# A change to a kernel

A Trainium2 kernel in raw Bass. Each change is traced through the code before it is run; then its result is given, and at the end why.

## The inputs

From the reference program:

~~~python
D_MODEL = 1024
BATCH = 1
SEQ = 256
DEPTH = 2
CHUNK = 64
EPS = 1e-6
ROPE_BASE = 10000.0
RET_HEADS = 4
RET_DIM = 128
RET_VDIM = 128
ATT_HEADS = 8
ATT_DIM = 64
ATT_LEFT_CHUNKS = 8
REL_CLIP = 128
REL_SIZE = CHUNK - 1 + REL_CLIP + 1
SB_HEADS = 16
SB_DIM = 64
SB_BLOCK = 128
N_EXPERTS = 16
N_GROUPS = 4
TOP_K = 2
D_EXPERT = 512
N_EVEN = (DEPTH + 1) // 2
N_ODD = DEPTH // 2
RET_W = RET_HEADS * RET_DIM
RET_VW = RET_HEADS * RET_VDIM
ATT_W = ATT_HEADS * ATT_DIM
EVEN_IN = 2 * RET_W + 2 * RET_VW + 3 * ATT_W
EVEN_MIX = RET_VW + ATT_W
EVEN_SPLITS = (RET_W, 2 * RET_W, 2 * RET_W + RET_VW, 2 * RET_W + 2 * RET_VW,
               2 * RET_W + 2 * RET_VW + ATT_W, 2 * RET_W + 2 * RET_VW + 2 * ATT_W)
SB_W = SB_HEADS * SB_DIM
ODD_IN = 3 * SB_W
HEAD_DIM = 64
ROPE_DIM = HEAD_DIM // 4
ROPE_THETA = 500000.0
Q_BLOCK = 128
FOX_HEADS = D_MODEL // (2 * HEAD_DIM)
NSA_HEADS = D_MODEL // (2 * HEAD_DIM)
NSA_KV_GROUPS = 2
NSA_HPG = NSA_HEADS // NSA_KV_GROUPS
def setup_inputs(seed=0):
    out = dict(first_inputs(seed))
    for name, value in second_inputs(seed + 1).items():
        if name != "x":
            out[name + "_2"] = value
    return out
def setup_inputs(seed=0):
    import zlib
    import numpy as np
    out = dict(_drawn_inputs(seed))
    spreads = {}
    factors = {'att_q_norm_g': 8.0,
     'att_k_norm_g': 3.837,
     'ev_cmp_pos_k_2': 29.431,
     'ev_cmp_pos_v_2': 4.089,
     'od_lambda_2': 8.0,
     'od_subln_g_2': 64.0,
     'att_rel_bias': 3.241}
    for name, (base, spread) in spreads.items():
        noise = np.random.default_rng([zlib.crc32(name.encode()), seed]).standard_normal(out[name].shape)
        drawn = base * np.exp(spread * noise) if base else spread * noise
        out[name] = __import__('jax').numpy.asarray(drawn.astype(out[name].dtype))
    for name, factor in factors.items():
        out[name] = (out[name] * factor).astype(out[name].dtype)
    return out
~~~

## The kernel

This version passes the check below. Parts that the changes do not touch are left out, as marked.

~~~python
import concourse.bass as bass
from concourse import mybir
from contextlib import ExitStack
import numpy as np
F32 = mybir.dt.float32
F32R = mybir.dt.float32r
I32 = mybir.dt.int32
ALU = mybir.AluOpType
ACT = mybir.ActivationFunctionType
AX = mybir.AxisListType
S, D = 256, 1024
TB = S // 128
KD = D // 128
CHUNK = 64
RET_HEADS, RET_DIM = 4, 128
ATT_HEADS = 8
HD = 64
# ... lines 18 to 22 left out
SLOTS = 128
# ... lines 24 to 26 left out
NEG = -1.0e30
# ... lines 28 to 40 left out
    def __init__(self, sem, at=0):
        self.sem, self.at, self.n = sem, at, 0
    def up(self):
        self.n += 1
        return self.sem, 1
# ... lines 46 to 49 left out
        self.tiles, self.chunks, self.turns, self.splits = [], [], {}, []
# ... lines 51 to 81 left out
    def turn(self, name, items):
        self.turns[name] = (self.n_turns, items)
        self.n_turns += items
def make_plan():
# ... lines 86 to 125 left out
    for j in range(2):
# ... lines 127 to 133 stand in the diff
        group("odd_in", "act", then=mem if j == 1 else lambda: None)
        ada(1 <= j <= ADA_ODD)
# ... lines 136 to 142 stand in the diff
            st["cmp"] = p.tiles_of(2, split=False)
        group("ev_in", "act", min(512, EV_IN - 512 * j))
    p.turn("b0sparse", 8)
    p.turn("b0forget", 8)
    proj("ev_out", D, "dve")
# ... lines 148 to 160 left out
def build(nc, a, out):
    plan, st = make_plan()
    tiles, chunks, turns = plan.tiles, plan.chunks, plan.turns
    ctx = ExitStack()
    with ctx:
# ... lines 166 to 171 left out
        def sem(name):
            return ctx.enter_context(nc.semaphore(name))
# ... lines 174 to 177 left out
        X = sb("x_state", [128, TB, D])
        NB = sb("normed", [128, TB, D])
        PR = sb("projected", [128, TB * EVEN_IN])
        QK = sb("qk_features", [128, 16, S])
        AUX = sb("aux", [128, 3072])
# ... lines 183 to 187 left out
        CS = sb("constants", [128, a["consts"].shape[1]])
        GM = sb("feature_gains", [128, 12, KD])
        MOD = sb("modulation", [128, 2, 48])
        SCL = sb("gain_times_scale", [128, 4, KD])
        ABF = sb("ada_bias_features", [128, 2, 48])
        CF = sb("c_features", [128, KD])
# ... lines 194 to 198 left out
        SCR = sb("scratch", [128, 8, 384])
        ST = sb("small", [128, 320])
        VAR = sb("variance", [128, 32])
        ROOT = sb("root", [128, 32])
        RSD = sb("reciprocal_root", [128, 32])
        SS = sb("square_sums", [128, 8])
        PART = sb("partial_variance", [128, 4])
        EPS_ = sb("epsilon", [128, 1])
        WARM = sb("unused_results", [128, 40])
        KEY = sb("slot_key", [128, TB])
        CMB = sb("combine", [128, TB, PER_GROUP])
        FINI = sb("finisher", [128, TB])
# ... lines 211 to 220 left out
        ident, ones = CS[:, 0:128], CS[:, 256:384]
        before = CS[:, 128:256]
        strict = CS[:, 128:512]
        upto = CS[:, 512:640]
        after = CS[:, 640:768]
# ... lines 226 to 237 left out
        bias = AUX[:, :].rearrange("p (h n) -> p h n", h=ATT_HEADS)
        HT = QK[:, 0:8, :]
# ... lines 240 to 244 left out
        HH, HL = [PARTS[:, 2048 * i:2048 * (i + 1)].rearrange("p (k n) -> p k n", k=KD) for i in range(2)]
        ACC = [GB[:, 2, 512 * i:512 * (i + 1)] for i in range(2)]
        SCRF = SCR[:, :, :].rearrange("p a n -> p (a n)")
        PS = ctx.enter_context(nc.psum_tensor("banks", [128, 8, 512], F32))
        B = [PS[:, i, :] for i in range(8)]
# ... lines 250 to 269 left out
        turned = sem("transposed")
        turn_taken = [sem("transposed_taken_by_act"), sem("transposed_taken_by_dve")]
# ... lines 272 to 275 left out
        vec_done, act_done = sem("vec_done"), sem("act_done")
# ... lines 277 to 282 stand in the diff
        values_ready, out_high, out_split = sem("weighted_values"), sem("attention_out_high"), sem("attention_out_split")
# ... lines 284 to 299 stand in the diff
        scales_ready, gains_loaded, b1_mixed = sem("scales_ready"), sem("gains_loaded"), sem("b1_mixed")
        ask_act, told_act = sem("asked_of_act"), sem("done_by_act")
        plan_ready = sem("routing_ready")
        router_ready = sem("router_products")
# ... lines 304 to 326 left out
        rows_high, rows_by_vector = sem("token_rows_high"), sem("token_rows_by_vector")
# ... lines 328 to 333 left out
        CHOSEN = PRR[:, 4096:4352].rearrange("p (t n) -> p t n", t=TB)
        SEL = CHOSEN.bitcast(F32)
        SLOT_ROWS = PR[:, 5640:6664]
        BACK = PRR[:, 4352:5632]
        WSL = PR[:, 5632:5636]
        RWG = PR[:, 6664:6792].rearrange("p (k n) -> p k n", k=KD)
# ... lines 340 to 392 left out
        PCT = TAIL[:, 926:1182]
# ... lines 394 to 641 left out
        def _(eng):
# ... lines 643 to 666 left out
            def stay_busy(bank, count):
                for _ in range(count):
                    eng.matmul(B[bank][:, :], FILL[:, :], FILL[:, :].unsqueeze(1).to_broadcast([128, 4, 128]),
                               start=True, stop=True, skip_group_check=True)
            def turn(name, source, busy=()):
                first, items = turns[name]
                for i in range(items):
                    x = first + i
                    if i >= 4 and busy:
                        stay_busy(4, busy[i - 4])
                    if x >= 4:
                        eng.wait_ge(turn_taken[x % 2], (x - 4) // 2 + 1)
                    for tb in range(TB):
                        mm = eng.transpose(B[x % 4][:, tb * 128:(tb + 1) * 128], source(i, tb), ident)
                    mm.then_inc(*trn.up())
# ... lines 682 to 780 left out
            def project(name, width=lambda j: 512, between=lambda j: None, fresh=None, halfway=lambda j: None, state=None):
                for j, (ts, qs) in enumerate(st[name]):
                    if j == 0 and state is not None:
                        group_of_state(ts, qs, width(j), state)
                    else:
                        group(ts, qs, width(j), None if j else fresh, lambda: halfway(j))
                    between(j)
            def ada_part(j, i, bank):
                if j in IN_SPLITS:
                    n = IN_SPLITS.index(j)
                    if i == 0:
                        eng.wait_ge(chunk_loaded[n], 16 + 32)
                    w = (IN_HIGH, IN_LOW)[i][:, (len(st["even_in"]) * 2 - 3 + n) % SPLITS, :]
                else:
                    t = st["ada"][j][i]
                    loaded(t)
                    w = slot(t)
                w = w.rearrange("p (k n) -> p k n", k=4)
                for k in range(4):
                    mm = eng.matmul(B[bank][32 * k:32 * (k + 1), :], CF[:, 4 * i + k:4 * i + k + 1].to_broadcast([128, 32]),
                                    w[:, k, :], start=i == 0, stop=i == 1, skip_group_check=True)
                mm.then_inc(ada_used, 1)
            def ada_parts(j, bank):
                for i in range(2):
                    ada_part(j, i, bank)
# ... lines 806 to 909 left out
            def differences(P):
# ... lines 911 to 923 left out
                for t in range(ATT_HEADS + 2):
# ... lines 925 to 936 left out
                    if t >= 2:
# ... lines 938 to 943 left out
# ... lines 944 to 955 stand in the diff
                    eng.transpose(B[3][:, tb * 128:(tb + 1) * 128], SEL[:, tb, :], ident)
# ... lines 957 to 960 left out
            def turn_rows(G):
                for h in range(2):
                    eng.wait_ge(rows_taken, G * 2 + (h + 1))
# ... lines 964 to 1061 left out
            def fed(tb, h):
                return x_ready, 17 + 2 * tb + h
            def after_experts(l):
                return lambda tb, h: (x_ready, 4 * l + 3 + tb) if h else (moe["added"], 2 * l + tb + 1)
            def shift_products(l):
# ... lines 1067 to 1113 stand in the diff
                combine_weights()
                stay_busy(0, 6)
# ... lines 1116 to 1146 left out
            ada_part(3, 1, 5)
# ... lines 1148 to 1150 left out
            turn_normed("a0h1")
# ... lines 1152 to 1163 stand in the diff
                eng.matmul(b[:, 256:384], kT[:, 128:256], qT[:, 128:256], start=True, stop=True)\
# ... lines 1165 to 1174 left out
            def in_even(j):
                if j in (2, 3, 5):
# ... lines 1177 to 1183 stand in the diff
                    eng.wait_ge(a0_normed, 1)
# ... lines 1185 to 1196 stand in the diff
            eng.wait_ge(copied["act"], chunks[st["even_in"][5][1][1]]["done"])
            ada_parts(8, 6)
# ... lines 1199 to 1220 left out
            def within_out(j):
                if j == 0:
                    eng.wait_ge(out_split, PAIR_OUTS["a0"])
                    ada_parts(14, 0)
# ... lines 1225 to 1230 stand in the diff
            mem_steps(16, [half_of(B[5], i, 512) for i in range(2)])
# ... lines 1232 to 1257 left out
            for t in range(STICKS + 2):
# ... lines 1259 to 1270 left out
                if t >= 2:
# ... lines 1272 to 1277 left out
                    for e in range(2):
                        h, rows = 2 * (t - 2) + e, slice(HD * e, HD * (e + 1))
                        v = [P1[:, jb, 2048 + HD * h:2048 + HD * (h + 1)] for jb in range(TB)]
                        eng.matmul(B[6][rows, 0:256], v[0], A[:, e, 0:256], start=True, stop=False)
                        mm = eng.matmul(B[6][rows, 128:256], v[1], A[:, e, 256:384], start=False, stop=True)
                    mm.then_inc(stick_valued, 1)
                if t in (2, 4, 6, 8):
                    modulate(19 + t // 2, 7, 19 + t // 2)
# ... lines 1286 to 1292 stand in the diff
            HC = ST[:, 0:60]
            def sparse_source(i, tb):
# ... lines 1295 to 1301 stand in the diff
                    eng.wait_ge(cmp_dve, 1)
                    for i, t in enumerate(st["cmp"]):
                        loaded(t)
                        w1 = slot(t).rearrange("p (k n) -> p k n", k=16)
                        for k in range(16):
                            strip = slice(32 * (k % 4), 32 * (k % 4) + 32)
                            mm = eng.matmul(B[2 + i][strip, 0:128], XS[i][:, k, :], w1[:, k, :], start=k < 4, stop=k >= 12,
                                            skip_group_check=True)
# ... lines 1310 to 1459 left out
            feed_forward(0)
# ... lines 1461 to 1467 stand in the diff
            turns_taken("b1k")
            eng.wait_ge(copied["act"], chunks[st["od_in"][-1][1][-1]]["done"])
            differences(P3)
            stay_busy(4, 12)
# ... lines 1472 to 1479 left out
        def _(eng):
# ... lines 1481 to 1548 left out
            def take_project(name, dst, end=len(plan.splits), first=lambda j: None, then=lambda j: None, by=lambda i: 1.0):
                for j, (ts, qs) in enumerate(st[name]):
                    last = min(end, tiles[ts[1]]["split"] + 3)
                    splits(last)
                    first(j)
                    take_chunks(qs, lambda i: dst(j, i), by)
                    then(j)
            sq, warmed = [0], [0]
            def warm(function):
                warmed[0] += 1
                eng.activation(WARM[:, warmed[0] - 1:warmed[0]], EPS_[:, :], function)
            def square(dst, src, at):
                sq[0] += 1
                eng.activation(dst, src, ACT.Square, accum_out=SS[:, at:at + 1]).then_inc(squares, 1)
# ... lines 1563 to 1569 left out
            def norm_x(n):
                warm(ACT.Sqrt)
                for tb in range(TB):
                    if n:
                        eng.wait_ge(x_ready, 2 * n - 1 + tb)
                    elif tb == 0:
                        eng.wait_ge(x_loaded, 16)
                    square(NB[:, tb, :], X[:, tb, :], tb)
                    if n:
                        eng.wait_ge(squares, sq[0])
                        eng.activation(ROOT[:, tb:tb + 1], SS[:, tb:tb + 1], ACT.Sqrt, scale=1.0 / D, bias=EPS_[:, :])\
                           .then_inc(root_ready, 1)
# ... lines 1582 to 1600 stand in the diff
                eng.wait_ge(squares, sq[0])
                eng.activation(ROOT[:, to:to + 1], SS[:, sums:sums + 1], ACT.Sqrt, scale=1.0 / D,
                               bias=PART[:, part:part + 1]).then_inc(root_ready, 1)
            def norm_rows(places, only=range(4)):
                seen = set()
# ... lines 1606 to 1636 left out
            def await_ask():
                asked[0] += 1
                eng.wait_ge(ask_act, asked[0])
# ... lines 1640 to 1710 left out
            def experts_pass(m, P, G, l, y, used_at, high_at, exact):
# ... lines 1712 to 1752 left out
                if not exact:
                    for h in range(2):
                        eng.wait_ge(xg_taken, (G + 1) * 8 - 4 * l + 4 * h)
# ... lines 1756 to 1758 left out
                for h in range(2):
                    ins = eng.activation(y_high(y, h), B[h][:, :], ACT.Copy)
                ins.then_inc(m["y_high"], 1)
# ... lines 1762 to 1776 stand in the diff
                eng.wait_ge(xg_taken, 36 * l + 4)
                high_gathered(0)
                eng.wait_ge(rows_by_vector, 6 * l + 6)
# ... lines 1780 to 1798 left out
            def copy_ada(j, bank):
                eng.wait_ge(ada_used, 2 * (STRIPS.index(j) + 1))
                eng.activation(ACC[j % 2], B[bank][:, :], ACT.Copy).then_inc(ada_copied, 1)
# ... lines 1802 to 1821 left out
            eng.wait_ge(squares, sq[0])
            take_root(SS, TB, D)
# ... lines 1824 to 1826 left out
# ... lines 1827 to 1835 stand in the diff
# ... lines 1836 to 1838 left out
                for tb, q in enumerate(qs):
# ... lines 1840 to 1872 left out
            copy_ada(9, 6)
            attention(Pairs("a0", P0), HIGH_AHEAD["a0"], in_a0)
# ... lines 1875 to 1881 stand in the diff
# ... lines 1882 to 1885 left out
            take_project("odd_in", lambda j, tb: P1[:, tb, j * 512:(j + 1) * 512],
# ... lines 1887 to 1889 left out
            for t in range(STICKS + 3):
                if t < STICKS:
# ... lines 1892 to 1895 left out
                    eng.activation(g, g, ACT.Exp, scale=-1.0).then_inc(*done.up())
                    eng.wait_ge(*done.now())
                    eng.activation(g, g, ACT.Ln, bias=1.0).then_inc(stick_log, 1)
# ... lines 1899 to 1903 left out
                if 2 <= t < STICKS + 2:
                    eng.wait_ge(stick_valued, t - 1)
# ... lines 1906 to 1912 stand in the diff
# ... lines 1913 to 1917 left out
            for j, (ts, qs) in enumerate(st["ev_in"]):
                lo = 512 * EV_ORDER[j]
                splits(first_split + (4, 6, 8, 10, 11, 12)[j])
                if j == 4:
                    eng.wait_ge(gates_summed, 1)
# ... lines 1923 to 2049 left out
        def _(eng):
            vec = Count(vec_done)
            V = eng.tensor_tensor
# ... lines 2053 to 2110 left out
            def norm_x():
                sqn[0] += TB
                for tb in range(TB):
# ... lines 2114 to 2117 left out
                    ins = eng.tensor_scalar(NB[:, tb, :], X[:, tb, :], RSD[:, tb:tb + 1], None, ALU.mult)
                ins.then_inc(normed, 1)
            def norm_and_take_raw(l):
                sqn[0] += TB
                for tb in range(TB):
                    roots[0] += 1
                    eng.wait_ge(root_ready, roots[0])
                    eng.reciprocal(RSD[:, tb:tb + 1], ROOT[:, tb:tb + 1]).then_inc(*vec.up())
# ... lines 2126 to 2144 stand in the diff
                eng.wait_ge(rows_high, 2 * l + tb + 1)
                V(NL[tb], NB[:, tb, :], NH[tb].bitcast(F32), ALU.subtract).then_inc(rows_by_vector, 1)
            def project(name, end=len(plan.splits), between=lambda j: None, before=lambda j: None):
                for j, (ts, _) in enumerate(st[name]):
                    before(j)
                    splits(min(end, tiles[ts[1]]["split"] + 3))
                    between(j)
            def add_projected(name, gate, end=len(plan.splits), ahead=lambda j: None, behind=lambda j: None):
# ... lines 2153 to 2158 stand in the diff
                        tmp = PR[:, (q % 4) * 512:(q % 4 + 1) * 512]
# ... lines 2160 to 2166 stand in the diff
                for k in steps:
                    parts[0] += 1
                    eng.wait_ge(features_high, parts[0])
                    if gain is None:
                        ins = V(HL[:, k, :], B[first + k % 4][:, 0:S], HH[:, k, :].bitcast(F32), ALU.subtract)
                    else:
                        ins = eng.scalar_tensor_tensor(out=HL[:, k, :], in0=B[first + k % 4][:, 0:S], scalar=gain(k),
                                                       in1=HH[:, k, :].bitcast(F32), op0=ALU.mult, op1=ALU.subtract)
                    ins.then_inc(features_split, 1)
# ... lines 2176 to 2180 left out
            def part_of(sums, part):
                eng.tensor_scalar(PART[:, part:part + 1], SS[:, sums:sums + 1], 1.0 / D, EPS, ALU.mult, ALU.add)\
                   .then_inc(var_ready, 1)
# ... lines 2184 to 2352 left out
            def copy_ada(j, bank):
                eng.wait_ge(ada_used, 2 * (STRIPS.index(j) + 1))
                eng.tensor_copy(ACC[j % 2], B[bank][:, :]).then_inc(ada_copied, 1)
# ... lines 2356 to 2395 left out
            def route(l):
# ... lines 2397 to 2425 left out
                hot = ST[:, 256:264].rearrange("p (t g) -> p t g", t=TB)
                V(hot, mark, wide(gid.unsqueeze(2), 128, TB, GROUPS), ALU.is_equal).then_inc(groups_chosen, 1)
                base, rest = ST[:, 232:234], ST[:, 234:236]
                eng.tensor_scalar(base, gid, 8.0, float(SLOTS), ALU.add, ALU.mult).then_inc(*vec.up())
                settle()
                eng.tensor_scalar(rest, base, -1.0, float(SLOTS * (GROUPS - 1)), ALU.mult, ALU.add).then_inc(*vec.up())
                G = [SCR[:, tb, 0:64].rearrange("p (g j i) -> p g j i", g=4, j=4) for tb in range(TB)]
                E = [SCR[:, 2 + tb, 0:64].rearrange("p (g j i) -> p g j i", g=4, j=4) for tb in range(TB)]
                other = [wide(v4(sel)[:, tb].unsqueeze(2), 128, 4, 4, 4) for tb in range(TB)]
# ... lines 2435 to 2443 stand in the diff
                eng.tensor_reduce(pos, rk, AX.X, ALU.add).then_inc(*vec.up())
                settle()
                late, slot_in = ST[:, 230:232], ST[:, 236:238]
                eng.scalar_tensor_tensor(out=late, in0=pos, scalar=float(SLOTS), in1=rest, op0=ALU.is_ge, op1=ALU.mult)\
                   .then_inc(*vec.up())
                V(slot_in, pos, base, ALU.add).then_inc(*vec.up())
                settle()
# ... lines 2451 to 2458 stand in the diff
                settle()
                eng.tensor_reduce(ST[:, 222:223], tot, AX.X, ALU.add).then_inc(*vec.up())
                V(ST[:, 224:228], tot, iota4, ALU.mult).then_inc(*vec.up())
                for tb in range(TB):
                    V(G[tb], G[tb], E[tb], ALU.add).then_inc(*vec.up())
                settle()
                eng.tensor_reduce(ST[:, 223:224], ST[:, 224:228], AX.X, ALU.add).then_inc(*vec.up())
# ... lines 2466 to 2559 left out
            def add_scattered(m, l, n0, last, parts=range(4)):
                for c in parts:
# ... lines 2562 to 2567 left out
                    xs = X[:, tb, h * 512:(h + 1) * 512]
# ... lines 2569 to 2575 stand in the diff
                    ada_take(15, 6, 260)
# ... lines 2577 to 2620 left out
            def in_even(j):
# ... lines 2622 to 2627 left out
                if j == 2:
                    eng.wait_ge(copied["act"], chunks[st["even_in"][1][1][1]]["done"])
                    eng.wait_ge(late_loaded, LATE)
                    tmp = [NB[:, i // 2, (i % 2) * 512:(i % 2 + 1) * 512].rearrange("p (h n) -> p h n", h=8) for i in range(4)]
# ... lines 2632 to 2638 stand in the diff
                        for tb in range(TB):
                            to = 16 * tb + 8 * x
                            ins = eng.tensor_reduce(VAR[:, to:to + 8], a0_squares(tb, 2 + x).rearrange("p (h n) -> p h n", h=8),
                                                    AX.X, ALU.add)
                    ins.then_inc(var_ready, 1)
# ... lines 2644 to 2767 left out
            T = [NB[:, i // 2, (i % 2) * 512:(i % 2 + 1) * 512] for i in range(4)]
# ... lines 2769 to 2778 left out
            def in_ev(j):
# ... lines 2780 to 2789 left out
                if j == 2:
# ... lines 2791 to 2802 left out
                    for at in (0, 64):
# ... lines 2804 to 2810 stand in the diff
                    eng.wait_ge(cmp_pe, 1)
# ... lines 2812 to 2979 left out
            def in_od(j):
                if j == 1:
                    await_act()
                    V(LAM, VAR[:, 31:32], VAR[:, 30:31], ALU.subtract).then_inc(*vec.up())
                    lam_init = 0.8 - 0.6 * float(np.exp(-0.3))
# ... lines 2985 to 2988 left out
# ... lines 2989 to 3000 stand in the diff
            project("od_in", tiles[st["od_in"][-1][0][1]]["split"] + 2, in_od)
            differences()
            root(16)
            nb = NB[:, :, :].rearrange("p t (h n) -> p t h n", n=128)
# ... lines 3005 to 3015 left out
        def _(eng):
# ... lines 3017 to 3023 left out
# ... lines 3024 to 3030 stand in the diff
                ins = eng.memset(bias[0:CHUNK, :, at:at + CHUNK], NEG)
            ins.then_inc(bias_masked, 1)
            eng.wait_ge(x_ready, 4)
            eng.dma_start(GB[:, 0:2, :], a["gate_bias"][2:4].partition_broadcast(128)).then_inc(gates_loaded, 16)
            eng.wait_ge(x_ready, 8)
            for dst, src in ((negsel[0:HD], a["negsel"]), (negsel[HD:128], a["negsel"])):
                eng.dma_start(dst, src).then_inc(aux_loaded, 16)
            for l in range(2):
                eng.wait_ge(x_ready, 8 + 12 * l)
# ... lines 3040 to 3087 left out
    lead, (rows, columns) = w.shape[:-2], w.shape[-2:]
    blocks, steps = columns // width, rows // (256 * tiles)
    w = w.reshape(lead + (tiles, 2, steps, 128, blocks, width))
    at = len(lead)
# ... lines 3092 to 3115 left out
    rows = [g("norm1_g")[0], g("norm2_g")[0], g("norm1_g")[1], g("norm2_g")[1]]
# ... lines 3117 to 3127 left out
    at = np.clip(np.arange(S)[:, None] - np.arange(S)[None, :], -(CHUNK - 1), 128) + CHUNK - 1
# ... lines 3129 to 3145 left out
~~~

## The check

Each version is built for the chip and then run in the instruction-level simulator with its race detector on. The run must end, and the outputs must be finite and agree with the reference within bounds. A version can fail by a data race, a semaphore race, a deadlock, NaN or inf, wrong values, a read of memory that it has not written, or a refusal by the build. The simulator fills memory that was never written with NaN and refuses most reads of bytes that still belong to an earlier tile.

## Change 1, to the kernel above

~~~diff
--- before.py
+++ after.py
@@ -127,7 +127,7 @@
         ada(j)
         group("even_out", "dve")
     ada(ADA_OUT - 1)
-    p.turn("a0raw", 4)
+    p.turn("a0raw", 2)
     experts(0)
     p.turn("a1h1", KD)
     for j in range(6):
@@ -136,7 +136,7 @@
     p.turn("a1qk", 16)
     ada(ADA_A1)
     proj("odd_out", D, "dve")
-    p.turn("a1raw", 4)
+    p.turn("a1raw", 2)
     experts(1)
     for j in EV_ORDER:
         if j == EV_ORDER[-1]:
@@ -277,6 +277,7 @@
         squares = sem("squares_summed")
         var_ready, root_ready, normed = sem("variance_ready"), sem("root_ready"), sem("normed")
         x_ready, consts_made = sem("x_ready"), sem("constants_made")
+        x_half = sem("x_first_halves")
         scores_ready, shifted, probs_ready = sem("scores_ready"), sem("scores_shifted"), sem("probs_ready")
         probs_scaled, probs_turned = sem("probs_scaled"), sem("probs_transposed")
         probs_copied = [sem("probs_copied_by_act"), sem("probs_copied_by_dve")]
@@ -284,16 +285,16 @@
         diff_scores, diff_shifted, diff_probs = sem("diff_scores"), sem("diff_shifted"), sem("diff_probs")
         diff_joined, diff_turned, diff_copied = sem("diff_joined"), sem("diff_transposed"), sem("diff_copied")
         diff_values, diff_out, diff_squares = sem("diff_values"), sem("diff_out"), sem("diff_squares")
-        a0_rotated, a0_mixed, bias_masked = sem("a0_rotated"), sem("a0_mixed"), sem("bias_masked")
+        heads_rotated, a0_mixed, bias_masked = sem("heads_rotated"), sem("a0_mixed"), sem("bias_masked")
         a0_squared, a0_normed = sem("a0_heads_squared"), sem("a0_heads_normed")
-        a0_turned, a0_taken = sem("a0_pairs_transposed"), sem("a0_pairs_taken")
+        pieces_turned, pieces_taken = sem("pieces_transposed"), sem("pieces_taken")
         ret_scores, ret_decayed = sem("retention_scores"), sem("retention_decayed")
         ret_values, ret_squared = sem("retention_values"), sem("retention_squared")
         EPS_MADE, FILL_MADE, STICK_MADE = 1, 2, 3
         stick_scored, stick_log = sem("stick_scored"), sem("stick_log1p")
         stick_logs, stick_summed, stick_probs = sem("stick_logs"), sem("stick_summed"), sem("stick_probs")
         stick_valued, stick_high, stick_split = sem("stick_valued"), sem("stick_out_high"), sem("stick_out_split")
-        b0_roped, b1_roped, gates_summed = sem("b0_roped"), sem("b1_roped"), sem("gates_summed")
+        gates_summed = sem("gates_summed")
         gates_copied, pct_copied = sem("gates_copied"), sem("cmp_probs_copied")
         cmp_pe, cmp_act, cmp_dve = sem("compress_pe"), sem("compress_act"), sem("compress_dve")
         groups_chosen = sem("groups_chosen")
@@ -944,12 +945,17 @@
                         eng.matmul(o[:, 0:128], p[:, 0:128], v[0], start=True, stop=True)
                         eng.matmul(o[:, 128:256], p[:, 128:256], v[0], start=True, stop=False)
                         eng.matmul(o[:, 128:256], p[:, 256:384], v[1], start=False, stop=True).then_inc(diff_values, 1)
-            def gather(G):
+            def gather(G, l=None):
                 eng.wait_ge(slots_chosen, G + 1)
                 for h in range(2):
                     at = slice(h * 512, (h + 1) * 512)
                     for tb in range(TB):
+                        if l is not None and h == 0:
+                            eng.wait_ge(rows_high, 2 * l + tb + 1)
                         eng.matmul(B[4 + h][:, :], CHOSEN[:, tb, :], NH[tb][:, at], start=tb == 0, stop=False)
+                    for tb in range(TB):
+                        if l is not None and h == 0:
+                            eng.wait_ge(rows_by_vector, 6 * l + tb + 1)
                         mm = eng.matmul(B[4 + h][:, :], CHOSEN[:, tb, :], NL[tb][:, at], start=False, stop=tb == TB - 1)
                     mm.then_inc(rows_gathered, 1)
                 for tb in range(TB):
@@ -1067,47 +1073,53 @@
                 for k in range(KD):
                     mm = eng.matmul(B[2][:, 0:EXPERTS], MOD[:, l, 24 + k:25 + k].to_broadcast([128, 128]), RW[:, k, :],
                                     start=k == 0, stop=k == KD - 1)
-            def turn_raw(tb, first, rows):
-                eng.wait_ge(x_ready, rows)
-                for h in range(2):
-                    for k in range(4):
-                        at = (4 * h + k) * 128
-                        mm = eng.transpose(B[first + h][:, k * 128:(k + 1) * 128], X[:, tb, at:at + 128], ident)
-                    mm.then_inc(*trn.up())
+            def turn_raw(tb, bank, half):
+                for k in range(4):
+                    at = (4 * half + k) * 128
+                    mm = eng.transpose(B[bank][:, k * 128:(k + 1) * 128], X[:, tb, at:at + 128], ident)
+                return mm
+            def turn_first_halves(l):
+                for tb, bank in enumerate((3, 0)):
+                    eng.wait_ge(x_half, 2 * l + tb + 1)
+                    turn_raw(tb, bank, 0).then_inc(pieces_turned, 1)
+            def logits(tb, half):
+                for k in range(4 * half, 4 * half + 4):
+                    mm = eng.matmul(B[6 + tb][:, tb * 16:(tb + 1) * 16], HT[:, k, tb * 128:(tb + 1) * 128], RWG[:, k, :],
+                                    start=(k == 0), stop=(k == KD - 1))
+                return mm
             def route(l):
+                normed_n[0] += TB
+                eng.wait_ge(x_ready, 4 * l + 1)
+                turn_raw(0, 2, 1).then_inc(*trn.up())
                 eng.wait_ge(scales_ready, 3 * l + 3)
-                normed_n[0] += TB
-                turn_raw(0, 2, 4 * l + 1)
+                for tb in range(TB):
+                    eng.wait_ge(pieces_taken, 9 + 2 * l + tb)
+                    logits(tb, 0)
                 if l == 0:
-                    ada_part(15, 0, 6)
                     eng.wait_ge(mod_taken, 15)
-                turn_raw(1, 0, 4 * l + 2)
-                seen = turns[f"a{l}raw"][0] // 2
+                eng.wait_ge(x_ready, 4 * l + 2)
+                turn_raw(1, 1, 1).then_inc(*trn.up())
                 for tb, taken in enumerate(turn_taken):
-                    for k in range(KD):
-                        if k % 4 == 0:
-                            eng.wait_ge(taken, seen + k // 4 + 1)
-                        mm = eng.matmul(B[4 + tb][:, tb * 16:(tb + 1) * 16], HT[:, k, tb * 128:(tb + 1) * 128], RWG[:, k, :],
-                                        start=(k == 0), stop=(k == KD - 1))
-                    mm.then_inc(router_ready, 1)
+                    eng.wait_ge(taken, turns[f"a{l}raw"][0] // 2 + 1)
+                    logits(tb, 1).then_inc(router_ready, 1)
                 if l == 0:
-                    ada_part(15, 1, 6)
+                    ada_parts(15, 3)
                 stay_busy(0, 0 if l == 0 else 5)
-                hot = ST[:, 256:264].rearrange("p (t g) -> p t g", t=TB)
+                hot, both = ST[:, 256:264].rearrange("p (t g) -> p t g", t=TB), ST[:, 256:264]
                 eng.wait_ge(groups_chosen, l + 1)
-                eng.matmul(B[7][:, 0:4], before, hot[:, 0, :], start=True, stop=True)
-                eng.matmul(B[7][:, 4:8], ones, hot[:, 0, :], start=True, stop=False)
-                eng.matmul(B[7][:, 4:8], before, hot[:, 1, :], start=False, stop=True)
-                eng.matmul(B[7][:, 8:12], ones, hot[:, 0, :], start=True, stop=False)
-                eng.matmul(B[7][:, 8:12], ones, hot[:, 1, :], start=False, stop=True).then_inc(router_ready, 1)
+                eng.matmul(B[7][:, 0:8], before, both, start=True, stop=False, skip_group_check=True)
+                eng.matmul(B[7][:, 4:8], ones, hot[:, 0, :], start=False, stop=True, skip_group_check=True)\
+                    .then_inc(router_ready, 1)
+                for tb in range(TB):
+                    mm = eng.matmul(B[1][:, 0:4], ones, hot[:, tb, :], start=tb == 0, stop=tb == 1)
+                mm.then_inc(router_ready, 1)
             def experts(l):
                 route(l)
                 base = st[f"moe{l}"]
                 if l == 0:
                     modulate(15, 6, at=260)
-                stay_busy(0, 2 if l == 0 else 4)
-                eng.wait_ge(rows_by_vector, 6 * l + 2)
-                gather(5 * l)
+                stay_busy(0, 0 if l == 0 else 3)
+                gather(5 * l, l)
                 turn_rows(5 * l)
                 eng.wait_ge(plan_ready, 2 * l + 2)
                 over = eng.value_load(FLAG[0:1, 0:1], min_val=0, max_val=1)
@@ -1152,12 +1164,12 @@
             P0 = pview(EVEN_IN)
             def turn_a0(x, at):
                 if x >= 2:
-                    eng.wait_ge(a0_taken, x - 1)
+                    eng.wait_ge(pieces_taken, x - 1)
                 for i in range(2):
                     for tb in range(TB):
                         dst = B[x % 2][:, i * S + tb * 128:i * S + (tb + 1) * 128]
                         mm = eng.transpose(dst, P0[:, tb, at + i * 128:at + (i + 1) * 128], ident)
-                mm.then_inc(a0_turned, 1)
+                mm.then_inc(pieces_turned, 1)
             def retention_scores(h):
                 b, kT, qT = B[(2, 3, 0, 1)[h]], QK[:, 4 + h, :], QK[:, h, :]
                 eng.matmul(b[:, 0:256], kT[:, 0:128], qT, start=True, stop=True)
@@ -1177,7 +1189,7 @@
                     c = {2: 4, 3: 5, 5: 6}[j]
                     modulate(c, 2 + c % 2, c - 1)
                 if j == 3:
-                    eng.wait_ge(a0_rotated, 1)
+                    eng.wait_ge(heads_rotated, 1)
                     for x in range(4):
                         turn_a0(x, 256 * x)
                 if j == 5:
@@ -1185,12 +1197,12 @@
                     for x in range(4):
                         turn_a0(4 + x, 2048 + 256 * x)
                     eng.wait_ge(mod_taken, 7)
-                    eng.wait_ge(a0_taken, 4)
+                    eng.wait_ge(pieces_taken, 4)
                     for h in range(2):
                         retention_scores(h)
             def within_even(j):
                 if j == 6:
-                    eng.wait_ge(a0_taken, 8)
+                    eng.wait_ge(pieces_taken, 8)
                     for h in range(2, RET_HEADS):
                         retention_scores(h)
             project("even_in", fresh=by_pair, between=in_even, halfway=within_even)
@@ -1225,6 +1237,7 @@
                     shift_products(0)
                 else:
                     modulate(14, 1, at=4)
+                    turn_first_halves(0)
             project("even_out", halfway=within_out)
             experts(0)
             eng.wait_ge(moe["multiplied"], 2)
@@ -1286,7 +1299,7 @@
             stay_busy(0, 11)
             eng.wait_ge(mod_taken, 24)
             eng.wait_ge(stick_split, STICKS)
-            project("odd_out", halfway=lambda j: None if j else shift_products(1))
+            project("odd_out", halfway=lambda j: turn_first_halves(1) if j else shift_products(1))
             experts(1)
             P2 = pview(EV_IN)
             LF = ST[:, 0:256].rearrange("p (t n) -> p t n", t=TB)
@@ -1295,7 +1308,7 @@
                 return P2[:, tb, 1544 + i * 128:1672 + i * 128] if i < 4 else KD4[:, tb, i - 4, :]
             def in_ev(j):
                 if j == 3:
-                    eng.wait_ge(b0_roped, 1)
+                    eng.wait_ge(heads_rotated, 2)
                     turn("b0sparse", sparse_source)
                 if j == 4:
                     eng.wait_ge(gates_copied, 1)
@@ -1461,7 +1474,7 @@
             P3 = pview(OD_IN)
             def within_od(j):
                 if j in (4, 5):
-                    eng.wait_ge(b1_roped, j - 3)
+                    eng.wait_ge(heads_rotated, j - 1)
                     at = 1024 * (j - 4)
                     turn(("b1q", "b1k")[j - 4], lambda i, tb: P3[:, tb, at + i * 128:at + (i + 1) * 128])
             project("od_in", halfway=within_od, state=fed)
@@ -1582,19 +1595,26 @@
                 if not n:
                     eng.wait_ge(squares, sq[0])
                     take_root(SS, TB, D)
+            def square_first_halves(l):
+                for tb in range(TB):
+                    eng.wait_ge(x_half, 2 * l + tb + 1)
+                    square(NB[:, tb, 0:512], X[:, tb, 0:512], tb)
+            def take_raw(tb, bank, half):
+                return eng.activation(HT[:, 4 * half:4 * half + 4, tb * 128:(tb + 1) * 128],
+                                      B[bank].rearrange("p (k n) -> p k n", k=4), ACT.Copy)
+            def take_first_halves(l):
+                for tb, bank in enumerate((3, 0)):
+                    eng.wait_ge(pieces_turned, 9 + 2 * l + tb)
+                    take_raw(tb, bank, 0).then_inc(pieces_taken, 1)
             def norm_and_take_raw(l):
                 warm(ACT.Sqrt)
                 for tb in range(TB):
                     eng.wait_ge(x_ready, 4 * l + 1 + tb)
-                    square(NB[:, tb, :], X[:, tb, :], tb)
-                    eng.wait_ge(squares, sq[0])
-                    eng.activation(ROOT[:, tb:tb + 1], SS[:, tb:tb + 1], ACT.Sqrt, scale=1.0 / D, bias=EPS_[:, :])\
-                       .then_inc(root_ready, 1)
+                    square(NB[:, tb, 512:1024], X[:, tb, 512:1024], 2 + tb)
+                    root_of(2 + tb, tb, tb)
                     if tb == 0:
-                        for h in range(2):
-                            eng.wait_ge(turned, turns[f"a{l}raw"][0] + h + 1)
-                            eng.activation(HT[:, 4 * h:4 * h + 4, 0:128], B[2 + h].rearrange("p (k n) -> p k n", k=4), ACT.Copy)\
-                               .then_inc(turn_taken[0], 1)
+                        eng.wait_ge(turned, turns[f"a{l}raw"][0] + 1)
+                        take_raw(0, 2, 1).then_inc(turn_taken[0], 1)
             def root_of(sums, part, to):
                 roots[0] += 1
                 eng.wait_ge(var_ready, roots[0])
@@ -1762,15 +1782,15 @@
                 split_to(27)
             def experts(l):
                 first = tiles[st[f"moe{l}"]]
+                warm(ACT.Sigmoid)
                 for tb in range(TB):
                     eng.wait_ge(normed, 3 * l + tb + 3)
                     eng.activation(NH[tb], NB[:, tb, :], ACT.Copy).then_inc(rows_high, 1)
                     if tb == 0:
-                        warm(ACT.Sigmoid)
-                await_ask()
-                eng.activation(ST[:, 0:32], ST[:, 0:32], ACT.Sigmoid).then_inc(*told.up())
+                        await_ask()
+                        eng.activation(ST[:, 0:32], ST[:, 0:32], ACT.Sigmoid).then_inc(*told.up())
                 if l == 0:
-                    copy_ada(15, 6)
+                    copy_ada(15, 3)
                 splits(first["split"] + 2)
                 take_rows(5 * l)
                 take_gathered(5 * l, l, 0)
@@ -1827,9 +1847,9 @@
             P0 = pview(EVEN_IN)
             end = tiles[st["even_in"][-1][0][1]]["split"] + 1
             def take_a0(x, gain=1.0):
-                eng.wait_ge(a0_turned, x + 1)
+                eng.wait_ge(pieces_turned, x + 1)
                 eng.activation(QK[:, 2 * x:2 * x + 2, :].rearrange("p k n -> p (k n)"), B[x % 2][:, :], ACT.Copy, scale=gain)\
-                    .then_inc(a0_taken, 1)
+                    .then_inc(pieces_taken, 1)
             for j, (ts, qs) in enumerate(st["even_in"]):
                 at = 512 * EVEN_ORDER[j]
                 last = min(end, tiles[ts[1]]["split"] + 3)
@@ -1875,7 +1895,9 @@
             splits(tiles[st["even_out"][-1][0][1]]["split"])
             copy_ada(14, 0)
             take_project("even_out", None, tiles[st["even_out"][-1][0][1]]["split"] + 1)
+            square_first_halves(0)
             splits(tiles[st["moe0"]]["split"] + 1)
+            take_first_halves(0)
             norm_and_take_raw(0)
             experts(0)
             norm_x(2)
@@ -1906,7 +1928,8 @@
                     eng.activation(HH[:, t - 2, :], B[6][:, 0:S], ACT.Copy).then_inc(stick_high, 1)
                 if t >= STICKS:
                     splits(at_split[0] + 1)
-            take_project("odd_out", None)
+            take_project("odd_out", None, then=lambda j: None if j else square_first_halves(1))
+            take_first_halves(1)
             norm_and_take_raw(1)
             experts(1)
             warm(ACT.Sqrt)
@@ -2126,19 +2149,17 @@
                     settle()
                     eng.tensor_scalar(NB[:, tb, :], X[:, tb, :], RSD[:, tb:tb + 1], None, ALU.mult).then_inc(normed, 1)
                     if tb == 0:
-                        for h in range(2):
-                            eng.wait_ge(turned, turns[f"a{l}raw"][0] + h + 3)
-                            eng.tensor_copy(HT[:, 4 * h:4 * h + 4, 128:256], B[h].rearrange("p (k n) -> p k n", k=4))\
-                               .then_inc(turn_taken[1], 1)
+                        eng.wait_ge(turned, turns[f"a{l}raw"][0] + 2)
+                        eng.tensor_copy(HT[:, 4:8, 128:256], B[1].rearrange("p (k n) -> p k n", k=4)).then_inc(turn_taken[1], 1)
             def fold_gains(l):
                 eng.wait_ge(scales_ready, 3 * l + 2)
                 V(RWG, RW[:, :, :], wide(SCL[:, 2 * l + 1, :].unsqueeze(2), 128, KD, EXPERTS), ALU.mult).then_inc(*vec.up())
                 eng.tensor_copy(ROUTER_SHIFT, B[2][:, 0:EXPERTS]).then_inc(scales_ready, 1)
             def take_logits(l):
                 for tb in range(TB):
-                    eng.wait_ge(router_ready, 3 * l + tb + 1)
+                    eng.wait_ge(router_ready, 4 * l + tb + 1)
                     to = slice(tb * EXPERTS, (tb + 1) * EXPERTS)
-                    ins = eng.scalar_tensor_tensor(out=ST[:, to], in0=B[4 + tb][:, to], scalar=RSD[:, tb:tb + 1],
+                    ins = eng.scalar_tensor_tensor(out=ST[:, to], in0=B[6 + tb][:, to], scalar=RSD[:, tb:tb + 1],
                                                    in1=ROUTER_SHIFT, op0=ALU.mult, op1=ALU.add)
                 ins.then_inc(ask_act, 1)
             def low_rows(l, tb):
@@ -2153,6 +2174,11 @@
                 for j, (ts, qs) in enumerate(st[name]):
                     splits(min(end, tiles[ts[1]]["split"] + 3))
                     ahead(j)
+                    if j:
+                        for tb in range(TB):
+                            sqn[0] += 1
+                            eng.wait_ge(squares, sqn[0])
+                            part_of(tb, tb)
                     for tb, q in enumerate(qs):
                         c = chunks[q]
                         eng.wait_ge(by_name[c["ready"][0]], c["ready"][1])
@@ -2160,7 +2186,7 @@
                         V(tmp, B[4 + q % 4][:, :], GB[:, gate, j * 512:(j + 1) * 512], ALU.mult).then_inc(copied["dve"], 1)
                         eng.wait_ge(copied["dve"], c["done"])
                         xs = X[:, tb, j * 512:(j + 1) * 512]
-                        V(xs, xs, tmp, ALU.add).then_inc(*((x_ready, 1) if j == 1 else vec.up()))
+                        V(xs, xs, tmp, ALU.add).then_inc(x_ready if j else x_half, 1)
                     behind(j)
             taken = copied["dve"]
             def low_parts(steps, gain=None, first=0):
@@ -2435,9 +2461,9 @@
                 own = [wide(v4(sel)[:, tb].unsqueeze(3), 128, 4, 4, 4) for tb in range(TB)]
                 for tb in range(TB):
                     V(E[tb], other[tb], own[tb], ALU.is_equal).then_inc(*vec.up())
-                low_rows(l, 1)
+                low_rows(l, 0)
                 eng.wait_ge(groups_chosen, l + 1)
-                eng.wait_ge(router_ready, 3 * l + 3)
+                eng.wait_ge(router_ready, 4 * l + 3)
                 rk, pos = ST[:, 204:212].rearrange("p (t g) -> p t g", t=TB), ST[:, 212:214]
                 V(rk, B[7][:, 0:8].rearrange("p (t g) -> p t g", t=TB), hot, ALU.mult).then_inc(*vec.up())
                 settle()
@@ -2451,8 +2477,10 @@
                 V(KEY[:, :], slot_in, late, ALU.add).then_inc(*vec.up())
                 settle()
                 choose(5 * l)
+                low_rows(l, 1)
                 tot = ST[:, 216:220]
-                eng.tensor_scalar(tot, B[7][:, 8:12], float(SLOTS), None, ALU.is_gt).then_inc(*vec.up())
+                eng.wait_ge(router_ready, 4 * l + 4)
+                eng.tensor_scalar(tot, B[1][:, 0:4], float(SLOTS), None, ALU.is_gt).then_inc(*vec.up())
                 for tb in range(TB):
                     V(G[tb], other[tb], own[tb], ALU.is_gt).then_inc(*vec.up())
                     V(E[tb], E[tb], wide(lower44.unsqueeze(1), 128, 4, 4, 4), ALU.mult).then_inc(*vec.up())
@@ -2569,7 +2597,6 @@
                     V(xs, xs, TMP[c % 2], ALU.add).then_inc(*((x_ready, 1) if last and h else (m["added"], 1)))
             def experts(l):
                 first = tiles[st[f"moe{l}"]]
-                low_rows(l, 0)
                 take_logits(l)
                 route(l)
                 if l == 0:
@@ -2632,7 +2659,7 @@
                     for tb in range(TB):
                         rotate(P0[:, tb, 0:1024].rearrange("p (h n) -> p h n", h=8), wide(cos_a[:, tb].unsqueeze(1), 128, 8, 64),
                                wide(sin_a[:, tb].unsqueeze(1), 128, 8, 64), 64, tmp)
-                    eng.memset(FINI[:, :], 0.0).then_inc(a0_rotated, 1)
+                    eng.memset(FINI[:, :], 0.0).then_inc(heads_rotated, 1)
                 if j == 3:
                     eng.wait_ge(a0_squared, 4)
                     for x in range(2):
@@ -2804,7 +2831,7 @@
                         eng.scalar_tensor_tensor(out=LF[:, :, at:at + 8], in0=zf, scalar=0.0, in1=az, op0=ALU.min,
                                                  op1=ALU.subtract).then_inc(*vec.up())
                     settle()
-                    eng.memset(FINI[:, :], 0.0).then_inc(b0_roped, 1)
+                    eng.memset(FINI[:, :], 0.0).then_inc(heads_rotated, 1)
                 if j == 3:
                     take_turned("b0sparse", lambda i: QK[:, 8 + i, :])
                 if j == 4:
@@ -2989,12 +3016,12 @@
                 if j == 2:
                     eng.wait_ge(copied["act"], chunks[st["od_in"][1][1][1]]["done"])
                     rope_heads(P3, 0, 16)
-                    eng.memset(FINI[:, :], 0.0).then_inc(b1_roped, 1)
+                    eng.memset(FINI[:, :], 0.0).then_inc(heads_rotated, 1)
                 if j == 4:
                     take_turned("b1q", lambda i: QK[:, i, :])
                     eng.wait_ge(copied["act"], chunks[st["od_in"][3][1][1]]["done"])
                     rope_heads(P3, 1024, 16)
-                    eng.memset(FINI[:, :], 0.0).then_inc(b1_roped, 1)
+                    eng.memset(FINI[:, :], 0.0).then_inc(heads_rotated, 1)
                 if j == 5:
                     take_turned("b1k", lambda i: QK[:, 8 + i, :])
                     splits(tiles[st["od_out"][0][0][1]]["split"] + 1)
@@ -3024,7 +3051,7 @@
             for dst, src in ((EARLY, a["early"]), (SCR[:, 0:RET_HEADS, :], a["decay"])):
                 eng.dma_start(dst, src).then_inc(late_loaded, 16)
             eng.wait_ge(late_loaded, LATE)
-            eng.wait_ge(a0_rotated, 1)
+            eng.wait_ge(heads_rotated, 1)
             eng.dma_start(bias, a["rel_bias"]).then_inc(late_loaded, 16)
             eng.wait_ge(late_loaded, LATE + 16)
             for at in (CHUNK, 256 + CHUNK):
~~~

### Trace

1. Hunks in order.
   - Plan: `a0raw` and `a1raw` shrink from 4 to 2 turns.
   - Semaphores: `x_half` is new; `heads_rotated` merges `a0_rotated`, `b0_roped`, `b1_roped`; `pieces_turned`/`pieces_taken` rename and extend the a0 pair.
   - PE `gather(G, l)`: waits per token block, banks 4 and 5.
   - PE route: raw transposes into banks 3, 0 (first halves) and 2, 1 (second halves); logits in banks 6, 7; ada 15 in bank 3; ranks in bank 7, totals in bank 1.
   - PE experts: the `rows_by_vector` wait before `gather` is removed and `gather` gets `l`. `turn_a0`, `in_even`, `within_even`, `within_out`, `odd_out`, `in_ev`, `within_od`: waits renamed, first halves called halfway.
   - ACT: half squares into `SS[0:2]` and `SS[2:4]`, `root_of` with `PART`, `take_raw`; expert order and the `copy_ada` bank.
   - DVE: one raw take, `router_ready` at 4 per layer, `part_of` in `add_projected`, `x_half`, moved `low_rows`, totals from bank 1.
   - The remaining DVE and DMA hunks rename rotation signals.

2. `heads_rotated` has only DVE increments: a0 makes 1, b0 makes 2, b1 makes 3 and 4. PE waits 1, 2, then `j - 1` = 3 and 4 for j = 4, 5. The DMA queue waits 1. Every count agrees.

3. `pieces_turned`: `turn_a0` runs x = 0..7, giving 8. Layer 0 first halves give 9, 10 and layer 1 gives 11, 12. ACT waits `9 + 2 * l + tb`, the same numbers. `pieces_taken` advances equally on ACT, and PE waits 9..12. PE alone raises one, ACT alone the other, so no two engines meet one wait.

4. Can logits overwrite a projection chunk not yet read? `logits(1, 0)` writes bank 7 before `x_ready` reaches `4l + 2`. EVEN_IN is 3584, so seven groups of two chunks are 0..13. `even_out` is then 14, 15 (j = 0, banks 6, 7) and 16, 17 (j = 1, banks 4, 5). If only projections add chunks, `odd_in` takes 18..29 and `odd_out` 30..33, again banks 6, 7, 4, 5. Banks 6 and 7 are thus drained before `x_half`, and logits follow it through `pieces_taken`. `gather` writes 4 and 5 after `x_ready` 4l + 2. The new banks fit exactly.

5. First-half banks. In layer 0, bank 0 held ada 14, which `copy_ada(14, 0)` evacuates before `modulate(14, 1, at=4)` can use it; that modulate precedes `turn_first_halves(0)` in PE order. Bank 1 takes modulate 14 and is rewritten by `turn_raw(1, 1, 1)` after `eng.wait_ge(mod_taken, 15)`. In layer 1, `stick_split` and `mod_taken` 24 precede `odd_out`. Bank 3 receives ada 15 only after `pieces_taken` 9 and the logits.

6. Bank 2: does `turn_raw(0, 2, 1)`, now ahead of `scales_ready` 3l + 3, overwrite the router shift? `fold_gains` reads `B[2][:, 0:EXPERTS]`. The only printed order left is `x_ready` 4l + 1. If `fold_gains` runs between the j = 0 and j = 1 chunks, DVE's later `x_ready` follows that read, since the Trainium skill calls the DVE queue strict FIFO. The call site is left out, so this stays a residual risk.

7. Does the halfway wait deadlock? PE stops inside group j = 1 for `x_half` 2l + 1 and 2l + 2. DVE raises these from j = 0 chunks, which PE has finished. DVE at j = 1 waits for squares; ACT makes them after its splits, needing only `x_half`. For layer 1, ACT squares after the j = 0 splits and before the j = 1 splits. PE then resumes. ACT's `take_first_halves` needs only transposes PE has issued. No cycle appears in printed lines.

8. Squares and roots: ACT makes two first-half and two second-half squares per layer. DVE adds 2 in `add_projected` and TB in `norm_and_take_raw`, total 4. `part_of` raises `var_ready` twice and `root_of` consumes two. The root is `SS[2 + tb]/D + PART[tb]`, where PART already holds first half / D + EPS; epsilon enters once. Could `if j:` catch `ev_out` through the same helper? Those callers are left out; `fed` asks for x_ready `17 + 2 * tb + h`, one count per half, which suggests another routine.

9. Removing `vec.up()` from j = 0 takes those X writes out of `settle()`. `ST`-side counts shrink with `vec` itself, so settling stays consistent.

10. HT writes land in `QK[:, 0:8]` during the out projection. ACT writes only after `pieces_turned`; the skill says PE matmuls complete in program order, so older attention reads of QK are over. The projection's printed features are HH and HL in PARTS. The first use of HT by logits waits `pieces_taken`, the second `turn_taken`.

11. Turn counts: PE raises `trn` twice in route. With `a0h1` at 0..7 (KD items, assuming no hidden turn), `a0raw` starts at 8; `seen` = 4, each taker adds one, and the wait is 5. ACT waits turned 9, DVE 10. The following turns keep parity but move by two banks mod 4 until `a1raw` restores alignment. `turn` uses `x % 4`; `low_parts` uses `B[first + k % 4]`. Whether `turn_normed` counts banks by x or by k is left out; a mismatch would give wrong values in a1.

12. Rank arithmetic: `B[7][:, 0:8]` gets before·hot for both blocks, then `[4:8]` adds ones·hot0. Start on the first matmul sets the bits, so the second accumulates, as the skill's `has_written` rule states. It clears bits in bank 7 while the old tb = 1 logits lie there, but `groups_chosen` follows `take_logits`. The stop covers a subset of columns, with `skip_group_check=True`. Totals add both hot blocks in bank 1 after `turn_taken[1]`. Router counts are 4l + 1..4, as waited.

13. Bank 1 is read by `tot` after `low_rows(l, 1)`, which releases gather. Expert output in `B[h]` follows `plan_ready`. `turn_rows` comes earlier and its banks are left out, so a clash there cannot be shown.

14. `gather` waits `rows_high` 2l + 1, 2l + 2 and `rows_by_vector` 6l + 1, 6l + 2. ACT makes NH[0], answers the sigmoid request, then makes NH[1]. DVE asks before either `low_rows`, and PE logits need neither, so the chain moves. For h = 1 all rows are already present. `copy_ada(15, 3)` is fed before PE waits on `groups_chosen`, and modulate 15 precedes the SEL transposes into bank 3.

15. Weighing: no printed line yields a certain fault. The residuals are the bank-2 order, the two-bank turn shift and the banks of `turn_rows`, all resting on left-out lines. The riskiest new access is `logits(1, 0)` in bank 7, closed by chunk 15 being the bank's last user and drained before `x_half`. A pass is forecast; of the faults, a data race on bank 2 or bank 1 would be likeliest.

Verdict before the run: it passes the check (chance of passing: 74 in 100).

### Result

The version passed the check. It also gave the right result on a Trainium2 chip.

## Why change 1 passed

A near version failed with a data race:

~~~text
RaceCondition: Single-core race (core 0)
READ(aux_rounded_53) without proper synchronization with prior op WRITE(aux_rounded_53) which is Activation instruction #562, but this READ is only synchronized with Activation instructions through #561.
Prior Instruction I-8793 : ACT Activation wait:S[normed]>=7 out=[dt.float32r@aux_rounded_53_set+2048:[[3072, 128], [1, 1024]]] in=[dt.float32@normed_set+1024:[[2048, 128], [1, 1024]], 0, 1, 0] func=ActivationFunctionType.Copy  update:S[token_rows_high]++1
[cut]
~~~

From that version to this one:

~~~diff
--- before.py
+++ after.py
@@ -951,4 +951,6 @@
                     at = slice(h * 512, (h + 1) * 512)
                     for tb in range(TB):
+                        if l is not None and h == 0:
+                            eng.wait_ge(rows_high, 2 * l + tb + 1)
                         eng.matmul(B[4 + h][:, :], CHOSEN[:, tb, :], NH[tb][:, at], start=tb == 0, stop=False)
                     for tb in range(TB):
~~~

The version holds because `gather`, when it is given `l`, waits for each row block before its first read of it. It can most easily break in the high-half loop: `eng.matmul(B[4 + h][:, :], CHOSEN[:, tb, :], NH[tb][:, at], start=tb == 0, stop=False)`. The change removed `eng.wait_ge(rows_by_vector, 6 * l + 2)`, which earlier ordered both NH blocks, because `low_rows(l, tb)` itself waits `rows_high`. It also put the Sigmoid between ACT's two NH copies and moved `low_rows(l, 1)` after `choose(5 * l)`. `slots_chosen` therefore no longer implies that NH[1] is written.

The line that closes this is `eng.wait_ge(rows_high, 2 * l + tb + 1)`.

The near version lacks it. Its message names an ACT Copy waiting `S[normed]>=7` and reading `normed_set+1024`. By `3 * l + tb + 3` that is l = 1, tb = 1, so NH[1]; its update is `token_rows_high`. The read was synchronized only through #561, likely the Sigmoid placed just before that copy. The message cuts the reader off; the only lines that differ put the wait before PE's NH matmuls at h = 0, so the reader is the NH[1] one there. The wait for l = 1, tb = 1 is 4, the count that copy reaches. In layer 0 `copy_ada(15, 3)` follows both copies on ACT and likely ordered the read there.

The rule, from the message: a read must be synchronized with the write it depends on.

The trace in hindsight. The forecast was right. Step 14 decided it: it set `rows_high` 2l + 1, 2l + 2 and `rows_by_vector` 6l + 1, 6l + 2 against their writers and saw h = 1 covered. It did not say that `slots_chosen` alone fails to cover NH[1], and step 15 ranked `logits(1, 0)` as riskiest instead. 

Steps 6, 11 and 13 left bank 2, the two-bank turn shift and the `turn_rows` banks open on left-out lines; the pass shows no fault in this run, and the chip gave the right result. Step 4 assumed only projections add chunks, step 5 relied on the unseen body of `modulate`, and step 8 guessed that `ev_out` uses another routine.

To carry over. When one late wait that covered several row blocks is split up and the producers are reordered, check that each block's read has its own wait on its producer, because the signal that releases the other operand may no longer imply it.
